# A change to a kernel

A Trainium2 kernel in Tile. Each change is traced through the code before it is run; then its result is given, and at the end why.

## The inputs

From the reference program:

~~~python
D_MODEL = 1024
BATCH = 1
SEQ = 256
DEPTH = 1
CHUNK = 64
SG_BLOCK = 128
A_WIDTH = 1024
A_GROUPS = 8
A_GROUP_DIM = A_WIDTH // A_GROUPS
B_WIDTH = 1024
B_GROUPS = 8
CONV_WIDTH = 3
D_FF = 4 * D_MODEL
N_BRANCHES = 2
EPS = 1e-6
IN_COLS = 2 * A_WIDTH + 3 * B_WIDTH + N_BRANCHES * D_MODEL
D_MIX = D_MODEL
D_MLSTM = D_MIX // 2
D_MOBA = D_MIX - D_MLSTM
MLSTM_HEADS = 4
MLSTM_HEAD_DIM = D_MLSTM // MLSTM_HEADS
MLSTM_CHUNK = 64
CONV_WIDTH_2 = 4
MOBA_HEADS = 8
MOBA_HEAD_DIM = D_MOBA // MOBA_HEADS
MOBA_BLOCK = 256
MOBA_TOPK = 3
MOBA_Q_CHUNK = 32
N_GROUPS = 4
EXPERTS_PER_GROUP = 8
N_EXPERTS = N_GROUPS * EXPERTS_PER_GROUP
EXPERT_TOPK = 2
D_EXPERT = 512
MOE_ROW_BLOCK = 256
IN_COLS_2 = 4 * D_MLSTM + 2 * MLSTM_HEADS + 3 * D_MOBA
_drawn_inputs = setup_inputs
def setup_inputs(seed=0):
    out = dict(first_inputs(seed))
    for name, value in second_inputs(seed + 1).items():
        if name != "x":
            out[name + "_2"] = value
    return out
def setup_inputs(seed=0):
    import zlib
    import numpy as np
    out = dict(_drawn_inputs(seed))
    spreads = {}
    factors = {'b_gate': 8.0,
     'b_ada_2': 2.906,
     'g_norm1_2': 8.0,
     'b_conv_2': 8.0,
     'g_mlstm_head_2': 8.0,
     'g_norm2_2': 5.031,
     'b_router_group_2': 8.0,
     'b_router_expert_2': 8.0,
     'g_final_2': 2.86}
    for name, (base, spread) in spreads.items():
        noise = np.random.default_rng([zlib.crc32(name.encode()), seed]).standard_normal(out[name].shape)
        drawn = base * np.exp(spread * noise) if base else spread * noise
        out[name] = __import__('jax').numpy.asarray(drawn.astype(out[name].dtype))
    for name, factor in factors.items():
        out[name] = (out[name] * factor).astype(out[name].dtype)
    return out
~~~

## The kernel

This version passes the check below. Parts that the changes do not touch are left out, as marked.

~~~python
from contextlib import ExitStack
import concourse.bass as bass
import concourse.tile as tile
from concourse import mybir
from concourse._compat import with_exitstack
F32 = mybir.dt.float32
F32R = mybir.dt.float32r
I32 = mybir.dt.int32
U32 = mybir.dt.uint32
AF = mybir.ActivationFunctionType
OP = mybir.AluOpType
AX = mybir.AxisListType
PSUM = bass.MemoryType.PSUM
EPS = 1e-6
D = 1024
T = 256
NE = 32
NP = NE // 2
CAP = 64
NR = 40
NB = 4
PL = 1
PRM = {}
# ... lines 24 to 28 left out
NPRM = _off
CST = {}
# ... lines 31 to 35 left out
NCST = _off
class Half:
    def __init__(self, src, users, pieces):
        self.src, self.users, self.pieces = src, users, pieces
        self.tile = self.mate = None
    @property
    def v(self):
        return self.tile.rearrange("p (k c) -> p k c", k=4)
class Group:
    def __init__(self, slot, mode, act, k0, banks, first, last, evac):
        self.slot, self.nk, self.mode, self.act = slot, 4 * len(slot), mode, act
        self.k0, self.banks, self.first, self.last, self.evac = k0, banks, first, last, evac
# ... lines 48 to 50 left out
def tile_fused(ctx: ExitStack, tc: tile.TileContext, I, out, dbg=None):
# ... lines 52 to 54 left out
    cp = ctx.enter_context(tc.tile_pool(name="const", bufs=1))
    ap_ = ctx.enter_context(tc.tile_pool(name="acts", bufs=1))
    wp = ctx.enter_context(tc.tile_pool(name="wring", bufs=1))
    cv = ctx.enter_context(tc.tile_pool(name="conv", bufs=1))
    tp = ctx.enter_context(tc.tile_pool(name="tmp", bufs=4))
    sm = ctx.enter_context(tc.tile_pool(name="small", bufs=2))
    pp = ctx.enter_context(tc.tile_pool(name="psum", bufs=1, space=PSUM))
    ctx.enter_context(tc.manual_schedule())
    def dump(name, t):
        if name in dbg:
            sp.dma_start(dbg[name], t)
    def bank(i):
        return pp.tile([128, 512], F32, tag=f"P{i}", name=f"P{i}")
    def big(tag, shape, dt=F32):
        return ap_.tile(list(shape), dt, tag=tag, name=tag)
    def tmp(shape=(128, 2, 256), dt=F32):
        return tp.tile(list(shape), dt, tag="t", name="t")
    def small(shape, dt=F32, name="s", bufs=2):
        return sm.tile(list(shape), dt, tag=name, name=name, bufs=bufs)
    def v2(ps):
        return ps.rearrange("p (j t) -> p j t", j=2)
    cst = cp.tile([128, NCST], F32, name="cst")
    prm = cp.tile([128, NPRM], F32, name="prm")
    xT = big("X", (128, 8, 256))
    area_c = big("C", (128, 8 * 259))
    wlo_all = [cv.tile([128, 2, 2, 512], F32R, tag=f"WL{i}", name="wlo") for i in range(2)]
    rw = cp.tile([128, 8, NR], F32, name="rw")
    brow = cp.tile([128, NR], F32, name="brow")
    misc = cp.tile([128, 4], F32, name="misc")
# ... lines 84 to 87 left out
    sc_ = cp.tile([128, 8], F32, name="sc")
    mod = cp.tile([128, 48], F32, name="mod")
    G1 = cp.tile([128, 8], F32, name="G1")
    G2 = cp.tile([128, 8], F32, name="G2")
    gq = cp.tile([128, 8, 2], F32, name="gq")
    def C(n):
        o, w = CST[n]
        return cst[:, o:o + w]
    ident, tri, iota = C("ident"), C("tri"), C("iota")
    ones = C("ones").to_broadcast([128, 128])
    def V(n, i):
        return prm[:, PRM[n] + i:PRM[n] + i + 1]
    def pv(n):
        return prm[:, PRM[n]:PRM[n] + 8]
    def modv(i):
        return mod[:, 8 * i:8 * i + 8]
# ... lines 104 to 106 left out
    def issue(tag, pl=wp):
        if state["next"] >= len(loads):
            free.append((tag, pl))
            return
        s = loads[state["next"]]
        state["next"] += 1
        fill(s, tag, pl)
    def fill(s, tag, pl, also=()):
        s.tile = pl.tile([128, 2048], F32, tag=tag, name=tag)
# ... lines 116 to 128 left out
    def use(s):
        s.users -= 1
        if s.users == 0:
            issue(s.tag, s.pool)
    def add_slot(src, users, pieces=1):
        s = [Half(src[i], users, pieces) for i in range(2)]
        loads.extend(s)
        return s
    steps = []
    convd = {}
    late = []
    def fn(f, *a):
        steps.append(("f", lambda: f(*a)))
    def group(g, hooks=None):
        hooks = hooks or {}
        for kp in range(g.nk // 2):
            steps.append(("u", g, kp))
            for f in hooks.get(kp, ()):
                steps.append(("f", f))
    def conv(j, units):
# ... lines 149 to 156 left out
        hi = cv.tile([128, 2, 512], F32R, tag="whi", name="whi", bufs=NB)
# ... lines 158 to 200 left out
    def split(*parts):
        for hi, lo, src in parts:
            act.activation(hi, src, AF.Copy)
        for hi, lo, src in parts:
            dve.tensor_tensor(lo, src, hi.bitcast(F32), op=OP.subtract)
    def half_of(name, m, t):
        return A[name][0][:, m:m + 2, :], A[name][1][:, m:m + 2, :], t
    def newton(y, v, w, iters):
        a = small([128, w], name=f"nwa{w}")
        b = small([128, w], name=f"nwb{w}")
        for _ in range(iters):
            dve.tensor_tensor(a, y, y, op=OP.mult)
            dve.scalar_tensor_tensor(b, a, -0.5, v, op0=OP.mult, op1=OP.mult)
            dve.scalar_tensor_tensor(y, b, 1.5, y, op0=OP.add, op1=OP.mult)
# ... lines 215 to 227 left out
    def diag(r):
        dg = tmp((128, 2, 128))
        for n in range(2):
            dve.tensor_scalar(dg[:, n, :], ident, r[:, n:n + 1], None, op0=OP.mult)
        return dg
    def bcast_tok(r, b, dg=None):
        dg = dg or diag(r)
        ps = bank(b)
        pe.matmul(ps[:, 0:256], ones, dg.rearrange("p n t -> p (n t)"), start=True, stop=True)
        return ps[:, 0:256]
    def keep(ps):
        act.activation(rb1, ps, AF.Copy)
        return rb1
    def tok_mm(ps, sq, k, rhs, first, last):
        for n in range(2):
            pe.matmul(ps[:, n * 128:(n + 1) * 128], sq[:, n * 128:(n + 1) * 128], rhs,
                      start=first and n == 0, stop=last, skip_group_check=True)
    def mean_eps(ps, scale, eps, name):
        v = small([128, 2], name=name)
        dve.tensor_scalar(v, ps[:, 0:256:128], scale, eps, op0=OP.mult, op1=OP.add)
        return v
    def mac(e, y, z, w):
        if e is pool:
            pool.tensor_scalar(pmac, z, w, None, op0=OP.mult)
            pool.tensor_tensor(y, y, pmac, op=OP.add)
        else:
            dve.scalar_tensor_tensor(y, z, w, y, op0=OP.mult, op1=OP.add)
    A = {}
    st = {}
    def pair(tag, name):
        A[name] = tuple(big(f"{tag}{i}", (128, 8, 256), F32R) for i in range(2))
    def h_of(n):
        return lambda: A[n]
    MM = [0, 1, 2]
    mmi = [0]
    def mmb(n=2):
        r = []
        for _ in range(n):
            r.append(MM[mmi[0] % len(MM)])
            mmi[0] += 1
        return r
# ... lines 269 to 271 left out
        def op(k):
            w = s[k // 4].v[:, k % 4, :]
            if k == 0:
                dve.tensor_scalar(adac, w, sc_[:, 0:1], None, op0=OP.mult)
            else:
                dve.scalar_tensor_tensor(adac, w, sc_[:, k:k + 1], adac, op0=OP.mult, op1=OP.add)
            if k % 4 == 3:
                use(s[k // 4])
        def turn():
            sl["ar"] = small([128, 4, 4], name="ar", bufs=1)
            t = tmp((128, 16, 32))
            dve.transpose(t.rearrange("p b c -> p (b c)"), adac)
            dve.tensor_reduce(sl["ar"].rearrange("p f q -> p (f q)"), t, AX.X, OP.add)
        def fin():
            ps = bank(3)
            for q in range(4):
                pe.matmul(ps[32 * q:32 * q + 32, 0:4], C("sel"), sl["ar"][:, :, q], start=True, stop=True,
                          skip_group_check=True, tile_position=(0, 32 * q))
            ba = PRM["bada"]
            dve.tensor_tensor(mod[:, 4 * i:4 * i + 4], ps[:, 0:4], prm[:, ba + 4 * i:ba + 4 * i + 4], op=OP.add)
        return [(s[k // 4], lambda k=k: op(k)) for k in range(8)] + [(s[1], turn, 1), (s[1], lambda: None, 1), (s[1], fin)]
    def ada_pe(i, r):
        if (i, r) == (4, 0):
            st["adaps"] = bank(3)
        ps = st["adaps"]
        s = sl["ada", i][r]
        for q in range(4):
            k = 4 * r + q
            pe.matmul(ps[32 * q:32 * q + 32, :], cwin[:, k, 31 - i:63 - i], s.v[:, q, :], start=(i, r) == (4, 0),
                      stop=(i, r) == (5, 1), skip_group_check=True, tile_position=(0, 32 * q))
        use(s)
    def ada_pe_out1():
        st["adasb"] = tmp((128, 512))
        act.activation(st["adasb"], st["adaps"], AF.Copy)
    def ada_pe_out2(b):
        po = bank(b)
        for f in range(4):
            pe.matmul(po[:, f * 32:(f + 1) * 32], st["adasb"][:, f * 128:(f + 1) * 128], C("sel"),
                      start=f == 0, stop=True, skip_group_check=True)
        ba = PRM["bada"]
        o = po[:, 0:128].rearrange("p (f i) -> p i f", f=4)[:, 4:6, :]
        dve.tensor_tensor(mod[:, 16:24].rearrange("p (i f) -> p i f", f=4), o,
                          prm[:, ba + 16:ba + 24].rearrange("p (i f) -> p i f", f=4), op=OP.add)
# ... lines 315 to 333 left out
    def ev_xs(ch):
        def f(ps):
            if ch == 0:
                st["zx"] = area_c[:, 0:8 * 258].rearrange("p (k t) -> p k t", k=8)
                pool.memset(st["zx"][:, :, 0:2], 0.0)
            for j in range(2):
                m = 4 * ch + 2 * j
                dve.tensor_tensor(st["zx"][:, m:m + 2, 2:258], v2(ps[j]),
                                  st["rxb"][:, None, :].to_broadcast([128, 2, 256]), op=OP.mult)
        return f
# ... lines 344 to 359 left out
    def ev_u(ch):
        def f(ps):
            if ch == 0:
                pair("E", "a")
            ts = [tmp() for j in range(2)]
            for j, t in enumerate(ts):
                act.activation(t, v2(ps[j]), AF.Gelu)
            for j, t in enumerate(ts):
                m = 4 * ch + 2 * j
                dve.tensor_tensor(t, t, st["mx"][:, m:m + 2, :], op=OP.mult)
            split(*(half_of("a", 4 * ch + 2 * j, t) for j, t in enumerate(ts)))
        return f
# ... lines 372 to 386 left out
    def ev_sig(ch, tag, name, off):
        def f(ps):
            if ch == 0:
                st[name] = big(tag, (128, 8, 256))
            for m4 in range(4):
                m = 4 * ch + m4
                act.activation(st[name][:, m, :], ps[m4 // 2][:, (m4 % 2) * 256:(m4 % 2 + 1) * 256], AF.Sigmoid,
                               bias=V("bgate", off + m))
        return f
    def ev_bg(ch):
        def f(ps):
            if ch == 0:
                pair("F", "c")
            ts = [tmp() for j in range(2)]
            for j, t in enumerate(ts):
                m = 4 * ch + 2 * j
                dve.tensor_tensor(t, v2(ps[j]), st["y"][:, m:m + 2, :], op=OP.mult)
            split(*(half_of("c", 4 * ch + 2 * j, t) for j, t in enumerate(ts)))
        return f
    def ev_pa(ch):
        def f(ps):
            for j in range(2):
                m = 4 * ch + 2 * j
                s = st["sga"][:, m:m + 2, :]
                dve.tensor_tensor(s, v2(ps[j]), s, op=OP.mult)
        return f
    def ev_pb(ch):
        def f(ps):
            if ch == 0:
                pair("H", "m")
            ts = [tmp() for j in range(2)]
            for j, t in enumerate(ts):
                m = 4 * ch + 2 * j
                dve.tensor_tensor(t, v2(ps[j]), st["sgb"][:, m:m + 2, :], op=OP.mult)
                dve.tensor_tensor(t, t, st["sga"][:, m:m + 2, :], op=OP.add)
            split(*(half_of("m", 4 * ch + 2 * j, t) for j, t in enumerate(ts)))
        return f
# ... lines 424 to 447 left out
    def ff_norm1():
        ps = bank(4)
        for j in range(2):
            tok_mm(ps, st["sqs"][:, j, :], j, ones, j == 0, j == 1)
        st["rff"] = rsqrt(mean_eps(ps, 1.0 / D, EPS, "msff"), 2, True)
    def ff_norm2():
        st["rffb"] = keep(bcast_tok(st["rff"], 5, st["dg"]))
    def ev_f1(c):
        def f(ps):
            if c == 0:
                st["z"] = [big(f"H{i}", (128, 2, 4, 256), F32R) for i in range(2)]
            t4 = st["z"][c % 2]
            A["z", c] = (t4[:, 0], t4[:, 1])
            ts = [tmp() for j in range(2)]
            for j, t in enumerate(ts):
                dve.scalar_tensor_tensor(t, v2(ps[j]), 0.0, st["rffb"][:, None, :].to_broadcast([128, 2, 256]),
                                         op0=OP.max, op1=OP.mult)
            for t in ts:
                act.activation(t, t, AF.Square)
            split(*(half_of(("z", c), 2 * j, t) for j, t in enumerate(ts)))
        return f
    def ev_f2(ps):
        st["sq2"] = big("E0", (128, 8, 256))
        for j in range(2):
            x2 = xT[:, 2 * j:2 * j + 2, :]
            dve.tensor_tensor(x2, v2(ps[j]), x2, op=OP.add)
            act.activation(st["sq2"][:, 2 * j:2 * j + 2, :], x2, AF.Square)
    def ev_f2m(m, ps):
        x2 = xT[:, 4 + m, :]
        dve.tensor_tensor(x2, ps, x2, op=OP.add)
        act.activation(st["sq2"][:, 4 + m, :], x2, AF.Square)
        for k in {0: (), 2: (0, 1, 2, 4), 1: (3, 6), 3: (5,)}[m]:
            bn_sum(k)
    def g1_prep():
        pool.memset(gq, 1.0)
        dve.tensor_tensor(gq[:, :, 0], pv("gfin"), pv("gfin"), op=OP.mult)
        dve.tensor_scalar(gq[:, :, 0], gq[:, :, 0], EPS, None, op0=OP.add)
        dve.scalar_tensor_tensor(G1, modv(1), 1.0, pv("g1"), op0=OP.add, op1=OP.mult)
        dve.tensor_tensor(G1, G1, pv("gfin"), op=OP.mult)
    def bn_sum(m):
        if m == 0:
            st["psR"] = bank(4)
        for n in range(2):
            pe.matmul(st["psR"][:, n * 128:(n + 1) * 128], st["sq2"][:, m, n * 128:(n + 1) * 128],
                      gq[:, m, None, :].to_broadcast([128, 64, 2]), start=m == 0 and n == 0, stop=m == 7,
                      skip_group_check=True)
    def bn_r(i):
        v = small([128, 2], name="msR")
        dve.tensor_scalar(v, st["psR"][:, i:256:128], 1.0 / D, (EPS * EPS, EPS)[i], op0=OP.mult, op1=OP.add)
        st["R", i] = rsqrt(v, 2, True)
    def bn_hn():
# ... lines 499 to 501 left out
        for k in range(9):
# ... lines 503 to 510 left out
            if k in (2, 4):
                conv(late[0], units)
                late.pop(0)
    def bn_xb1():
        st["r1b"] = keep(bcast_tok(st["R", 1], 4, st["dg"]))
    def bn_xb2(k0):
        for k in range(k0, k0 + 4):
            dve.scalar_tensor_tensor(xT[:, k, :], xT[:, k, :], V("gfin", k), st["r1b"], op0=OP.mult, op1=OP.mult)
    def conv_gates(j):
        hi = cv.tile([128, 8, 128], F32R, tag="whi", name="whi", bufs=NB)
        lo = wlo_all[(j + shift) % NB // 2][:, (j + shift) % 2].rearrange("p a (b c) -> p (a b) c", c=128)
        pool.memset(hi.bitcast(F32), 0.0)
        pool.memset(lo.bitcast(F32), 0.0)
        g = gw.rearrange("p (k a c) -> p k a c", k=8, a=2)
        h4 = hi[:, :, 0:64].rearrange("p k (a c) -> p k a c", a=2)[:, :, :, 0:4]
        l4 = lo[:, :, 0:64].rearrange("p k (a c) -> p k a c", a=2)[:, :, :, 0:4]
        act.activation(h4, g, AF.Copy)
        dve.tensor_tensor(l4, g, h4.bitcast(F32), op=OP.subtract)
        return hi, lo
# ... lines 530 to 542 left out
    def gate_chain():
# ... lines 544 to 547 left out
        act.activation(ab, ab, AF.Exp, scale=-1.0)
        act.activation(ab, ab, AF.Ln, bias=1.0)
        dve.tensor_scalar(mn, gf, 0.0, None, op0=OP.min)
        dve.tensor_tensor(mn, mn, ab, op=OP.subtract)
        o = tmp()
        on, cf = o[0:4, 0, :], o[0:4, 1, :]
        dve.memset(on, 1.0)
        dve.tensor_tensor_scan(cf, on, mn, 0.0, op0=OP.mult, op1=OP.add)
# ... lines 556 to 558 left out
        dve.tensor_tensor_scan(b_, on, a_, 0.0, op0=OP.mult, op1=OP.max)
# ... lines 560 to 562 left out
    def gate_tr():
        a_, b_, nm = st["rows"]
        ps = bank(3)
        for i, r in ((0, a_), (1, nm)):
            for n in range(2):
                c = 8 * i + 4 * n
                pe.transpose(ps[:, c:c + 4], r[:, n * 128:(n + 1) * 128], ident[0:4, 0:4])
        aT = small([128, 8], name="aT")
        act.activation(aT, ps[:, 0:8], AF.Copy)
        st["aT"], st["enp"] = aT, ps
# ... lines 573 to 588 left out
    def gate_exp():
        st["en"] = small([128, 8], name="en")
        act.activation(st["en"], st["enp"][:, 8:16], AF.Exp)
        for h in range(4):
            w = st["sc"][:, h, :]
            act.activation(w, w, AF.Exp, scale=-1.0)
            wv = w.rearrange("p (b t) -> p b t", b=3)[:, 0::2, :]
            pool.affine_select(wv, wv, pattern=[[0, 2], [1, 128]], compare_op=OP.is_ge, fill=0.0,
                               base=0, channel_multiplier=-1)
    def ev_qk(ch):
        def f(ps):
            if ch == 0:
                st["zq"] = area_c[:, 0:8 * 259].rearrange("p (k t) -> p k t", k=8)
                pool.memset(st["zq"][:, :, 0:3], 0.0)
                st["qk"] = big("B", (128, 8, 256))
            zq = st["zq"]
            for j in range(2):
                m = 4 * ch + 2 * j
                act.activation(zq[:, m:m + 2, 3:259], v2(ps[j]), AF.Copy)
            for m in range(4 * ch, 4 * ch + 4):
                e = pool if m % 4 == 3 else dve
                y = st["qk"][:, m, :]
                e.tensor_scalar(y, zq[:, m, 3:259], V("wconv", 24 + m), V("bconv", m), op0=OP.mult, op1=OP.add)
                for k in (2, 1, 0):
                    mac(e, y, zq[:, m, k:k + 256], V("wconv", 8 * k + m))
        return f
    def qk_silu(ch):
        for j in range(2):
            y = st["qk"][:, 4 * ch + 2 * j:4 * ch + 2 * j + 2, :]
            act.activation(y, y, AF.Silu)
    def ev_vm(ps):
        st["vo"] = big("D", (128, 2, 1024))
        hq = [big(f"H{i}", (128, 2, 1024)) for i in range(2)]
        st["hq"] = [hq[i // 2][:, i % 2] for i in range(4)]
        vm = st["vo"][:, 0].rearrange("p (n d) -> p n d", n=2)
        for n in range(2):
            act.activation(vm[:, n, :], ps[n], AF.Copy)
    def ev_om(ps):
        for i in range(2):
            t = big(f"E{i}", (128, 2, 4, 256), F32R)
            A["mix", i] = (t[:, 0], t[:, 1])
        so = st["vo"][:, 1].rearrange("p (m t) -> p m t", m=4)
        for j in range(2):
            act.activation(so[:, 2 * j:2 * j + 2, :], v2(ps[j]), AF.Sigmoid)
        ts = [tmp() for j in range(2)]
        for h in range(4):
            dve.scalar_tensor_tensor(ts[h // 2][:, h % 2], st["hq"][3][:, h * 256:(h + 1) * 256], V("gml", h),
                                     so[:, h, :], op0=OP.mult, op1=OP.mult)
        split(*(half_of(("mix", 0), 2 * j, t) for j, t in enumerate(ts)))
    def ev_a(i, scale):
        def f(ps):
            o = st["hq"][i].rearrange("p (m c) -> p m c", m=2)
            for j in range(2):
                act.activation(o[:, j, :], ps[j], AF.Copy, scale=scale)
        return f
    vm = lambda: st["vo"][:, 0].rearrange("p (n d) -> p n d", n=2)
    numS = lambda: st["hq"][3].rearrange("p (h t) -> p h t", h=4)
    def ml_s(h, b):
        ps = bank(b)
        q, k = st["qk"][:, h, :], st["qk"][:, 4 + h, :]
        pe.matmul(ps[:, 0:256], k[:, 0:128], q, start=True, stop=True, skip_group_check=True)
        pe.matmul(ps[:, 256:384], k[:, 128:256], q[:, 128:256], start=False, stop=True, skip_group_check=True)
        w = st["sc"][:, h, :]
        dve.scalar_tensor_tensor(w, ps[:, 0:384], 128 ** -0.5, w, op0=OP.mult, op1=OP.mult)
    def ml_num(hh, b, bd):
        ps = bank(b)
        pd = bank(bd)
        st["num", hh], st["den", hh] = ps, pd
        for j in range(2):
            h = 2 * hh + j
            w = st["sc"][:, h, :]
            o = ps[:, j * 256:(j + 1) * 256]
            pe.matmul(o, vm()[:, 0, h * 128:(h + 1) * 128], w[:, 0:256], start=j == 0, stop=False,
                      skip_group_check=True)
            pe.matmul(o[:, 128:256], vm()[:, 1, h * 128:(h + 1) * 128], w[:, 256:384], start=False, stop=True,
                      skip_group_check=True)
        for j in range(2):
            h = 2 * hh + j
            w = st["sc"][:, h, :]
            pe.matmul(pd[:, j * 128:(j + 1) * 128], w[:, 0:128], ones, start=j == 0, stop=True, skip_group_check=True)
            o = pd[:, 256 + j * 128:256 + (j + 1) * 128]
            pe.matmul(o, w[:, 128:256], ones, start=False, stop=False, skip_group_check=True)
            pe.matmul(o, w[:, 256:384], ones, start=False, stop=True, skip_group_check=True)
        pv_ = ps.rearrange("p (j t) -> p j t", j=2)
        act.activation(numS()[:, 2 * hh:2 * hh + 2, :], pv_, AF.Copy)
        sq = tmp()
        act.activation(sq, pv_, AF.Square)
        st["sqm", hh] = sq
        if hh == 0:
            st["dn"] = small([128, 2, 4], name="dn")
        dn = st["dn"][:, :, 2 * hh:2 * hh + 2]
        d = pd[:, 0:512:128].rearrange("p (n j) -> p n j", n=2)
        e = st["en"].rearrange("p (n h) -> p n h", n=2)[:, :, 2 * hh:2 * hh + 2]
        dve.scalar_tensor_tensor(dn, d, -1.0, e, op0=OP.mult, op1=OP.max)
        dve.tensor_tensor(dn, d, dn, op=OP.max)
    def ml_ssq(hh, b):
        ps = bank(b)
        sq = st["sqm", hh]
        for j in range(2):
            for n in range(2):
                c = n * 256 + j * 128
                pe.matmul(ps[:, c:c + 128], sq[:, j, n * 128:(n + 1) * 128], ones, start=j == 0 and n == 0, stop=True,
                          skip_group_check=True)
        if hh == 0:
            st["vq"] = small([128, 2, 4], name="vq")
        dve.tensor_scalar(st["vq"][:, :, 2 * hh:2 * hh + 2], ps[:, 0:512:128].rearrange("p (n j) -> p n j", n=2),
                          1.0 / 128, None, op0=OP.mult)
    def ml_scale():
        v = st["vq"].rearrange("p n h -> p (n h)")
        dn = st["dn"].rearrange("p n h -> p (n h)")
        d2 = small([128, 8], name="d2")
        dve.tensor_tensor(d2, dn, dn, op=OP.mult)
        dve.scalar_tensor_tensor(v, d2, EPS, v, op0=OP.mult, op1=OP.add)
        st["rm"] = rsqrt(v, 8)
    def ml_rows(b):
        ps = bank(b)
        for n in range(2):
            pe.transpose(ps[0:4, n * 128:(n + 1) * 128], st["rm"][:, 4 * n:4 * n + 4], ident)
        r = tmp()
        st["srow"] = r[0:4, 0, :]
        act.activation(st["srow"], ps[0:4, 0:256], AF.Copy)
    def ml_fin(hh, b):
        ps = bank(b)
        for j in range(2):
            h = 2 * hh + j
            pe.matmul(ps[:, j * 256:(j + 1) * 256], ident[0:4, h:h + 1].to_broadcast([4, 128]), st["srow"],
                      start=j == 0, stop=True, skip_group_check=True)
        ns = numS()[:, 2 * hh:2 * hh + 2, :]
        dve.tensor_tensor(ns, ps.rearrange("p (j t) -> p j t", j=2), ns, op=OP.mult)
    amask = C("amask")
    def at_s(m, b0, b1):
        qT = st["hq"][0].rearrange("p (m t) -> p m t", m=4)[:, m, :]
        kT = st["hq"][1].rearrange("p (m t) -> p m t", m=4)[:, m, :]
        if m == 0:
            st["sm0"] = area_c[:, 0:5 * 384].rearrange("p (h s) -> p h s", h=5)
            st["sm1"] = big("B", (128, 3, 384))
        mx = small([128, 2, 3], name="mx", bufs=4)
        pss = []
        for hh, b in ((0, b0), (1, b1)):
            r = slice(64 * hh, 64 * hh + 64)
            ps = bank(b)
            pe.matmul(ps[:, 0:256], qT[r, 128:256], kT[r, :], start=True, stop=True, skip_group_check=True)
            pe.matmul(ps[:, 256:384], qT[r, 0:128], kT[r, 0:128], start=False, stop=True, skip_group_check=True)
            dg = ps[:, 128:384].rearrange("p (b t) -> p b t", b=2)
            dve.tensor_tensor(dg, dg, amask[:, None, :].to_broadcast([128, 2, 128]), op=OP.add)
            dve.tensor_reduce(mx[:, hh, :], ps[:, 0:384].rearrange("p (b t) -> p b t", b=3), AX.X, OP.max)
            pss.append(ps)
        dve.tensor_tensor(mx[:, :, 1], mx[:, :, 0], mx[:, :, 1], op=OP.max)
        dve.tensor_scalar(mx, mx, -1.0, None, op0=OP.mult)
        st["s", m] = (pss, mx)
    def at_e(m):
        pss, mx = st["s", m]
        sums = small([128, 2, 2], name="sums", bufs=4)
        sms = []
        for hh, ps in enumerate(pss):
            h = 2 * m + hh
            s = st["sm0"][:, h, :] if h < 5 else st["sm1"][:, h - 5, :]
            for n, c in ((0, slice(0, 256)), (1, slice(256, 384))):
                act.activation(s[:, c], ps[:, c], AF.Exp, bias=mx[:, hh, n + 1:n + 2], accum_out=sums[:, hh, n:n + 1])
            sms.append(s)
        st["p", m] = (sms, sums)
    def at_n(m):
        sms, sums = st["p", m]
        dve.reciprocal(sums, sums)
        for hh, s in enumerate(sms):
            e = pool if hh else dve
            for n, c in ((0, slice(0, 256)), (1, slice(256, 384))):
                e.tensor_scalar(s[:, c], s[:, c], sums[:, hh, n:n + 1], None, op0=OP.mult)
        st["p", m] = sms
    def at_t(m, b0, b1):
        st["pT", m] = []
        for hh, b in ((0, b0), (1, b1)):
            s = st["p", m][hh]
            ps = bank(b)
            pe.transpose(ps[:, 0:128], s[:, 256:384], ident)
            pe.transpose(ps[:, 128:256], s[:, 0:128], ident)
            pe.transpose(ps[:, 256:384], s[:, 128:256], ident)
            if hh:
                act.activation(s, ps[:, 0:384], AF.Copy)
            else:
                dve.tensor_copy(s, ps[:, 0:384])
            st["pT", m].append(s)
    def at_o(m, b):
        va = st["hq"][2].rearrange("p (n c) -> p n c", n=2)
        ps = bank(b)
        for hh in range(2):
            t = st["pT", m][hh]
            r = slice(64 * hh, 64 * hh + 64)
            c = slice(m * 128 + 64 * hh, m * 128 + 64 * hh + 64)
            pe.matmul(ps[r, 0:256], va[:, 0, c], t[:, 0:256], start=True, stop=False, skip_group_check=True,
                      tile_position=(0, 64 * hh))
            pe.matmul(ps[r, 128:256], va[:, 1, c], t[:, 256:384], start=False, stop=True, skip_group_check=True,
                      tile_position=(0, 64 * hh))
        split((A["mix", 1][0][:, m, :], A["mix", 1][1][:, m, :], ps[:, 0:256]))
    def ev_wo2(m, ps):
        if m == 0:
            st["sqx"] = [tmp() for j in range(4)]
        dve.scalar_tensor_tensor(xT[:, m, :], ps, modv(2)[:, m:m + 1], xT[:, m, :], op0=OP.mult, op1=OP.add)
        act.activation(st["sqx"][m // 2][:, m % 2, :], xT[:, m, :], AF.Square)
    def rt_sum(k):
        if k == 0:
            st["psl"] = bank(3)
        ps = st["psl"]
        for n in range(2):
            t = slice(n * 128, (n + 1) * 128)
            pe.matmul(ps[:, n * NR:(n + 1) * NR], xT[:, k, t], rw[:, k, :], start=k == 0 and n == 0, stop=k == 7,
                      skip_group_check=True)
        for n in range(2):
            t = slice(n * 128, (n + 1) * 128)
            pe.matmul(ps[:, 2 * NR + n:2 * NR + n + 1], st["sqx"][k // 2][:, k % 2, t], C("ones"),
                      start=False, stop=k == 7, skip_group_check=True)
    def mm_last(g, w):
        ahi, alo = g.act()
        for m in (0, 2, 1, 3):
            o = g.prev.ps[m // 2][:, (m % 2) * 256:(m % 2 + 1) * 256]
            c = slice(m * 128, (m + 1) * 128)
            for k in range(4):
                whi, wlo = w[k // 2]
                for i, (x, a) in enumerate(((whi, ahi), (whi, alo), (wlo, ahi))):
                    pe.matmul(o, x[:, k % 2, c], a[:, k, :], start=False, stop=k == 3 and i == 2, skip_group_check=True)
            g.evac(m, o)
    def ev_ch1(m, ps):
        ev_wo2(4 + m, ps)
        for k in {0: (0, 1), 2: (2, 3, 4), 1: (6,), 3: (5, 7)}[m]:
            rt_sum(k)
    def rt_bias():
        ps = bank(6)
        for k in range(8):
            pe.matmul(ps[:, 0:NR], modv(3)[:, k:k + 1].to_broadcast([128, 128]), rw[:, k, :], start=k == 0, stop=k == 7)
        st["psb"] = ps
    def rt_prep():
        dve.tensor_tensor(brow, st["psb"][:, 0:NR], brow, op=OP.add)
        dve.tensor_tensor(rw, rw, G2[:, :, None].to_broadcast([128, 8, NR]), op=OP.mult)
    def table(f):
        act.activation(small([128, 1], name="sq0"), C("ones"), f)
    I128 = [128, 2, 32]
    def router():
        ps = st["psl"]
        v = small([128, 2], name="msx")
        dve.tensor_scalar(v, ps[:, 2 * NR:2 * NR + 2], 1.0 / D, EPS, op0=OP.mult, op1=OP.add)
        r = rsqrt(v, 2, True)
        accs = [bank(4 + i) for i in range(4)]
        ht = big("E1", (128, 2, D))
        for q in range(4):
            n = q // 2
            for i in range(4):
                k = 4 * (q % 2) + i
                pe.matmul(accs[q][:, i * 128:(i + 1) * 128], xT[:, k, n * 128:(n + 1) * 128], ident,
                          start=i == 0, stop=False, skip_group_check=True)
            act.activation(ht[:, n, (q % 2) * 512:(q % 2 + 1) * 512], accs[q], AF.Copy, scale=r[:, n:n + 1])
        issue("X", ap_)
        rt = tmp((128, 512))
        lg = rt[:, 0:2 * NR].rearrange("p (n e) -> p n e", n=2)
        le, A1, A2, Am = (rt[:, 80 + 64 * i:144 + 64 * i].rearrange("p (n e) -> p n e", n=2) for i in range(4))
        dve.tensor_tensor(lg, ps[:, 0:2 * NR].rearrange("p (n e) -> p n e", n=2),
                          r[:, :, None].to_broadcast([128, 2, NR]), op=OP.mult)
        dve.tensor_tensor(lg, lg, brow[:, None, :].to_broadcast([128, 2, NR]), op=OP.add)
        g8 = small([128, 2, 8], name="g8", bufs=1)
        gx = small([128, 2, 8], U32, name="gx", bufs=1)
        e8 = small([128, 2, 8], name="e8", bufs=1)
        ex = small([128, 2, 8], U32, name="ex", bufs=1)
        for n in range(2):
            dve.max(g8[:, n, :], lg[:, n, 0:8])
        for n in range(2):
            dve.max_index(gx[:, n, :], g8[:, n, :], lg[:, n, 0:8])
        dve.tensor_tensor(le, C("grp32")[:, None, :].to_broadcast(I128), gx[:, :, 0:1].to_broadcast(I128),
                          op=OP.not_equal)
        dve.scalar_tensor_tensor(le, le, -1e30, lg[:, :, 8:NR], op0=OP.mult, op1=OP.add)
        for n in range(2):
            dve.max(e8[:, n, :], le[:, n, :])
        for n in range(2):
            dve.max_index(ex[:, n, :], e8[:, n, :], le[:, n, :])
        for i, a in enumerate((A1, A2)):
            dve.tensor_tensor(a, C("iota32")[:, None, :].to_broadcast(I128), ex[:, :, i:i + 1].to_broadcast(I128),
                              op=OP.is_equal)
        dve.tensor_tensor(Am, A1, A2, op=OP.add)
        pr = bank(3)
        pe.matmul(pr[:, 0:32], tri, Am[:, 0, :], start=True, stop=True, skip_group_check=True)
        pe.matmul(pr[:, 32:64], ones, Am[:, 0, :], start=False, stop=False, skip_group_check=True)
        pe.matmul(pr[:, 32:64], tri, Am[:, 1, :], start=False, stop=True, skip_group_check=True)
        rk = cp.tile(I128, F32, name="rk")
        dve.tensor_tensor(rk, pr[:, 0:64].rearrange("p (n e) -> p n e", n=2), Am, op=OP.mult)
        st.update(ht=ht, rk=rk, g8=g8, lg=lg, e8=e8, A1=A1, A2=A2, Am=Am, accs=accs)
    def route_weights():
        g8, lg, e8 = st["g8"], st["lg"], st["e8"]
        ng = small([128, 2], name="ng", bufs=1)
        dve.tensor_scalar(ng, g8[:, :, 0], -1.0, None, op0=OP.mult)
        sg = small([128, 2], name="sg", bufs=1)
        jk = small([128, 2, 8], name="jk", bufs=1)
        for n in range(2):
            act.activation(jk[:, n, :], lg[:, n, 0:8], AF.Exp, bias=ng[:, n:n + 1], accum_out=sg[:, n:n + 1])
        dl = small([128, 2], name="dl", bufs=1)
        dve.tensor_tensor(dl, e8[:, :, 1], e8[:, :, 0], op=OP.subtract)
        act.activation(dl, dl, AF.Exp)
        w1 = small([128, 2], name="w1", bufs=1)
        w2 = small([128, 2], name="w2", bufs=1)
        dve.scalar_tensor_tensor(w1, dl, 1.0, sg, op0=OP.add, op1=OP.mult)
        dve.reciprocal(w1, w1)
        dve.tensor_tensor(w2, w1, dl, op=OP.mult)
        wt = cp.tile(I128, F32, name="wt")
        for n in range(2):
            dve.tensor_scalar(wt[:, n, :], st["A1"][:, n, :], w1[:, n:n + 1], None, op0=OP.mult)
            dve.scalar_tensor_tensor(wt[:, n, :], st["A2"][:, n, :], w2[:, n:n + 1], wt[:, n, :], op0=OP.mult, op1=OP.add)
        st["wt"] = wt
        pc = bank(3)
        for n in range(2):
            pe.matmul(pc[:, 0:32], ones, st["Am"][:, n, :], start=n == 0, stop=n == 1)
        cm = small([128, 1], name="cm", bufs=1)
        dve.tensor_reduce(cm, pc[:, 0:32], AX.X, OP.max)
        ci = small([128, 1], I32, name="ci", bufs=1)
        dve.tensor_copy(ci, cm)
        st["cnt"] = ci
    adaq = []
    nhg = [0]
    ADA_AT = {8: 0, 11: 1, 14: 2, 17: 3, 20: 6, 23: 7, 25: 8, 28: 9, 30: 10, 32: 11}
    nslot = [0]
    def next_slot(*a):
        i = ADA_AT.get(nslot[0])
        if i is not None:
            adaq.extend(ada_ops(i))
        nslot[0] += 1
        return add_slot(*a)
    def add_group(slot, mode, actn, evac, hooks=None):
        group(Group(slot, mode, h_of(actn), 0, mmb(), True, True, evac), hooks)
    def both(slots, mode, actn, ev, hooks=None):
        for ch in range(2):
            add_group(slots(ch), mode, actn, ev(ch), (hooks or {}).get(ch))
    def s_in(g):
        return lambda ch: next_slot(I["w_in"][g, ch], 2, 2 if g == 1 else 1)
    def s_sq(n):
        return lambda ch: next_slot(I[n][ch], 2)
    gv = [Group(s_in(1)(ch), "T", h_of("xg"), 0, ([0, 1], [2, 4])[ch], True, True, None) for ch in range(2)]
    group(gv[0])
    group(gv[1], {3: [lambda: x_ss()]})
    gx = [Group(s_in(4)(ch), "F", h_of("xg"), 0, ([5, 6], [2, 3])[ch], True, True, None) for ch in range(2)]
    group(gx[0], {0: [lambda: st.update(dg=diag(st["rx"])), lambda: ev_v(0)(gv[0].ps)],
                  1: [lambda: ev_v(1)(gv[1].ps)], 2: [lambda: x_bc()], 3: [lambda: ev_xs(0)(gx[0].ps)]})
    group(gx[1], {0: [lambda: x_h(0)], 1: [lambda: x_h(2)],
                  2: [lambda: x_h(4), lambda: mix(0), lambda: mix(1)],
                  3: [lambda: x_h(6), lambda: mix(2), lambda: mix(3)]})
    MM[:] = [0, 1, 4, 5, 6, 7, 2]
    both(s_in(0), "F", "h", ev_u, {0: {0: [lambda: ev_xs(1)(gx[1].ps)]}})
    both(s_in(3), "F", "h", ev_cg)
    fn(lambda: st.update(ada=True))
    both(s_in(5), "F", "h", lambda ch: ev_sig(ch, "D", "sga", 0))
    both(s_in(2), "F", "h", ev_bg)
    both(s_sq("w_proj_a"), "F", "a", ev_pa)
    both(s_in(6), "F", "h", lambda ch: ev_sig(ch, "B", "sgb", 8))
    both(s_sq("w_proj_b"), "F", "c", ev_pb)
    fn(lambda: st.update(ada=False))
    both(s_sq("w_out"), "F", "m", ev_wo)
    MM[:] = [0, 1, 2]
    mmi[0] = 0
    acc = {}
    def f1(c, hooks=None):
        add_group(next_slot(I["w_ff1"][c], 2), "F", "xg", ev_f1(c), hooks)
    def f2(c):
        s = next_slot(I["w_ff2"][c], 2)
        for ch in range(2):
            g = Group([s[ch]], "L" if (c, ch) == (7, 1) else "F", h_of(("z", c)), 0, [4 + 2 * ch, 5 + 2 * ch], c == 0,
                      c == 7, (ev_f2, ev_f2m)[ch])
            g.prev = acc.get(ch)
            acc[ch] = g
            group(g)
    g0 = Group(next_slot(I["w_ff1"][0], 2), "F", h_of("xg"), 0, [6, 7], True, True, None)
    group(g0, {1: [ff_norm1], 2: [lambda: st.update(dg=diag(st["rff"]))]})
    f1(1, {0: [ff_norm2, lambda: ev_f1(0)(g0.ps)]})
    for c in range(8):
        if c == 6:
            fn(g1_prep)
        if 0 < c < 7:
            f1(c + 1)
        f2(c)
        if c == 0:
            fn(lambda: st.update(ada=True))
    for i in (4, 5):
        sl["ada", i] = add_slot(I["w_ada"][i], 1)
    sl["q"] = add_slot(I["w_in2"][0], 2)
    fn(ada_pe, 4, 0)
    fn(bn_sum, 7)
    fn(bn_r, 0)
    fn(ada_pe, 4, 1)
    fn(ada_pe, 5, 0)
    fn(bn_hn)
    fn(ada_pe, 5, 1)
    fn(rt_bias)
    fn(ada_pe_out1)
    fn(bn_r, 1)
    fn(table, AF.Ln)
    fn(lambda: st.update(dg=diag(st["R", 1])))
    def s_2(i):
        return add_slot(I["w_in2"][i], 2)
    def g2_prep():
        dve.scalar_tensor_tensor(G2, modv(4), 1.0, pv("g2"), op0=OP.add, op1=OP.mult)
    add_group(sl["q"], "F", "hn", ev_qk(0), {
        2: [bn_xb1, lambda: ada_pe_out2(3)], 3: [g2_prep, rt_prep]})
    steps.append(("u", Gates, 0))
    add_group(s_2(1), "F", "hn", ev_qk(1), {
        1: [gate_tr], 2: [gate_w], 3: [gate_exp]})
    add_group(s_2(2), "T", "hn", ev_vm, {
        0: [lambda: qk_silu(0)], 1: [lambda: qk_silu(1), lambda: bn_xb2(0)], 2: [lambda: bn_xb2(4)],
        3: [lambda: ml_s(0, 6), lambda: ml_s(1, 7)]})
    add_group(s_2(4), "F", "hn", ev_a(0, 0.125), {
        0: [lambda: ml_s(2, 3), lambda: ml_s(3, 4)], 1: [lambda: issue("M", ap_), lambda: dump("xb", xT)],
        2: [lambda: ml_num(0, 5, 6)], 3: [lambda: ml_num(1, 7, 3)]})
    add_group(s_2(5), "F", "hn", ev_a(1, 1.0), {
        0: [lambda: ml_ssq(0, 4)], 1: [lambda: ml_ssq(1, 5), ml_scale], 3: [lambda: ml_rows(6)]})
    add_group(s_2(3), "F", "hn", ev_om, {
        0: [lambda: ml_fin(0, 7), lambda: ml_fin(1, 3), lambda: at_s(0, 4, 5)], 1: [lambda: at_e(0), lambda: at_s(1, 6, 7)],
        2: [lambda: at_n(0), lambda: at_e(1), lambda: at_s(2, 3, 4)],
        3: [lambda: at_n(1), lambda: at_e(2), lambda: at_s(3, 5, 6), lambda: issue("H0", ap_)]})
    add_group(s_2(6), "T", "hn", ev_a(2, 1.0), {
        0: [lambda: at_n(2), lambda: at_e(3)], 1: [lambda: at_t(0, 7, 3), lambda: at_n(3)],
        2: [lambda: at_t(1, 4, 5)], 3: [lambda: at_t(2, 6, 7)]})
    wb = [[0, 1], [2, 7]]
    prev = {}
    def ev_ch0(ps):
        for m in range(4):
            ev_wo2(m, ps[m // 2][:, (m % 2) * 256:(m % 2 + 1) * 256])
    for h in range(2):
        s = add_slot(I["w_out2"][h], 2)
        for ch in range(2):
            last = (h, ch) == (1, 1)
            g = Group([s[ch]], "L" if last else "F", h_of(("mix", h)), 0, wb[ch], h == 0, h == 1,
                      (ev_ch0, ev_ch1)[ch] if h else None)
            g.prev = prev.get(ch)
            prev[ch] = g
            group(g, {
                (0, 0): {0: [lambda: issue("F0", ap_), lambda: issue("F1", ap_), lambda: at_t(3, 3, 4),
                             lambda: at_o(0, 5)],
                         1: [lambda: issue("C", ap_), lambda: at_o(1, 6), lambda: at_o(2, 3)]},
                (0, 1): {0: [lambda: at_o(3, 4), lambda: issue("H1", ap_), lambda: issue("B", ap_),
                             lambda: issue("D", ap_)], 1: [lambda: issue("E0", ap_)]},
                (1, 0): {0: [lambda: table(AF.Sqrt)], 1: [lambda: issue("WL0", cv)]},
                (1, 1): {}}[h, ch])
    fn(issue, "WL1", cv)
    fn(router)
    for p in range(NP):
        for nm in ("w_gate", "w_up", "w_down"):
            hv = [[Half(I[nm][e][i], 1, 1) for i in range(2)] for e in (2 * p, 2 * p + 1)]
            sl[nm, 2 * p], sl[nm, 2 * p + 1] = hv
            loads.extend(hv[j][i] for i in range(2) for j in range(2))
    last = loads[-2:]
    last[0].mate, last[1].mate = last[1], last[0]
    dve.memset(warm, 0.0)
    pw = bank(7)
    for i in range(4):
        pe.matmul(pw[:, 0:448], warm[:, 0:128], warm, start=True, stop=True)
    sp.dma_start(prm, I["prm"])
    state["next"] = 2
    for i in range(2):
        fill(loads[i], f"w{i}", wp, [(xT[:, 4 * i + 2 * q:4 * i + 2 * q + 2, :],
                                      I["xT"][:, 4 * i + 2 * q:4 * i + 2 * q + 2, :]) for q in range(2)])
    for i in range(2, 6):
        issue(f"w{i}")
    xtok = big("B", (128, 2, D))
    for n in range(2):
        sp.dma_start(xtok[:, n, :], I["x"][0, n * 128:(n + 1) * 128, :])
    sp.dma_start(cst, I["cst"])
    wb2 = big("E0", (128, 2, 8, 128))
    st["wsT"], st["bsb"] = wb2[:, 0], wb2[:, 1]
    sp.dma_start(wb2[:, 0], I["w_sT"])
    sp.dma_start(wb2[:, 1], I["b_s"].to_broadcast([128, 1024]).rearrange("p (g i) -> p g i", g=8))
    issue("w6")
    issue("w7")
    issue("w8")
    pool.memset(misc, 0.0)
    pool.dma_start(gw, I["w_gates"])
    pool.dma_start(rw, I["w_router"])
    pool.dma_start(brow, I["b_router"].to_broadcast([128, NR]))
    pool.dma_start(misc[0:4, 1:3], I["b_gates"])
    pool.memset(cwin, 0.0)
    act.activation(sc_, pv("c"), AF.Silu)
    pool.tensor_copy(cwin[:, :, 31], sc_)
    pair("F", "xg")
    units = [(s[1], s[2]) for s in steps if s[0] == "u"]
    shift = -len(units) % NB
    def x_g(k0):
        for k in range(k0, k0 + 2):
            hi, lo = A["xg"][0][:, k, :], A["xg"][1][:, k, :]
            act.activation(hi, xT[:, k, :], AF.Copy, scale=V("gmix", k))
            dve.scalar_tensor_tensor(lo, xT[:, k, :], V("gmix", k), hi.bitcast(F32), op0=OP.mult, op1=OP.subtract)
    for i in range(NB):
        conv(i, units)
        x_g(2 * i)
    def x_ss():
        ss = small([128, 2], name="ssx")
        act.activation(area_c[:, 0:D], xtok[:, 0], AF.Square, accum_out=ss[:, 0:1])
        dve.scalar_tensor_tensor(area_c[:, D:2 * D], xtok[:, 1], 1.0, xtok[:, 1], op0=OP.mult, op1=OP.mult,
                                 accum_out=ss[:, 1:2])
        vx = small([128, 2], name="msx0")
        dve.tensor_scalar(vx, ss, 1.0 / D, EPS, op0=OP.mult, op1=OP.add)
        st["rx"] = rsqrt(vx, 2)
    def x_bc():
        st["rxb"] = keep(bcast_tok(st["rx"], 3, st["dg"]))
        pool.memset(st["wsT"][64:128, :, 0:64], 0.0)
        pair("H", "h")
    def x_h(k0):
        for k in range(k0, k0 + 2, 2):
            t = tmp()
            pool.tensor_tensor(t, xT[:, k:k + 2, :], st["rxb"][:, None, :].to_broadcast([128, 2, 256]), op=OP.mult)
            for i in range(2):
                hi = A["h"][0][:, k + i, :]
                act.activation(hi, t[:, i, :], AF.Copy, scale=V("gmix", k + i))
                dve.scalar_tensor_tensor(A["h"][1][:, k + i, :], t[:, i, :], V("gmix", k + i), hi.bitcast(F32),
                                         op0=OP.mult, op1=OP.subtract)
    j = 0
    for s in steps:
        if s[0] == "u":
            unit_mm(j, units)
            if s[1].mode == "L":
                late.append(j + NB)
            else:
                conv(j + NB, units)
            j += 1
            for i in range(1 if s[1].last else 2):
                if st.get("ada") and adaq and adaq[0][0].tile is not None:
                    a = adaq.pop(0)
                    a[1]()
                    if len(a) > 2:
                        break
        else:
            s[1]()
    assert not adaq
    oot, xt, yw, g2row = (cv.tile([128, 1024], F32, tag="whi", name="whi", bufs=NB) for i in range(4))
    oo, ow, owT = oot[:, 0:256], oot[:, 256:512], [oot[:, 512:768], oot[:, 768:1024]]
    xt = xt.rearrange("p (k t) -> p k t", k=8)
    accs = st["accs"]
    def slots(v):
        return v.rearrange("p (n e s) -> p n e s", n=2, e=2)
    def onehot(p):
        for n in range(2):
            dve.tensor_tensor(slots(oo)[:, n], iota[:, None, :].to_broadcast([128, 2, 64]),
                              st["rk"][:, n, 2 * p:2 * p + 2, None].to_broadcast([128, 2, 64]), op=OP.is_equal)
            if CAP < 64:
                dve.memset(slots(oo)[:, n, :, CAP:], 0.0)
    def weighted(p):
        for n in range(2):
            pool.tensor_tensor(slots(ow)[:, n], slots(oo)[:, n],
                               st["wt"][:, n, 2 * p:2 * p + 2, None].to_broadcast([128, 2, 64]), op=OP.mult)
    def gather(q, b):
        ps = bank(b)
        for i in range(4):
            k = 4 * q + i
            for n in range(2):
                pe.matmul(ps[:, i * 128:(i + 1) * 128], st["ht"][:, n, k * 128:(k + 1) * 128],
                          oo[:, n * 128:(n + 1) * 128], start=i == 0 and n == 0, stop=n == 1, skip_group_check=True)
        for i in range(4):
            k = 4 * q + i
            o, p_, g, s = xt[:, k, :], ps[:, i * 128:(i + 1) * 128], G2[:, k:k + 1], modv(3)[:, k:k + 1]
            if q:
                act.activation(o, p_, AF.Identity, bias=s, scale=g)
            else:
                dve.tensor_scalar(o, p_, g, s, op0=OP.mult, op1=OP.add)
    def row_of(cols, dst, b):
        for c in range(2):
            dg = tmp((128, 4, 128))
            for i in range(4):
                k = 4 * c + i
                dve.tensor_scalar(dg[:, i, :], ident, cols[:, k:k + 1], None, op0=OP.mult)
            ps = bank(b[c])
            pe.matmul(ps, ones, dg.rearrange("p k f -> p (k f)"), start=True, stop=True)
            act.activation(dst[:, c * 512:(c + 1) * 512], ps, AF.Copy)
    def up(p, nm, i, ps):
        es = (2 * p, 2 * p + 1)
        for k in range(4 * i, 4 * i + 4):
            for j, e in enumerate(es):
                pe.matmul(ps[64 * j:64 * j + 64, :], xt[:, k, 64 * j:64 * j + 64], sl[nm, e][i].v[:, k % 4, :],
                          start=k == 0, stop=k == 7, skip_group_check=True, tile_position=(0, 64 * j))
        for e in es:
            use(sl[nm, e][i])
    def turn_weights(p):
        po = bank(1)
        for n in range(2):
            pe.transpose(po[:, n * 128:(n + 1) * 128], ow[:, n * 128:(n + 1) * 128], ident)
        act.activation(owT[p % 2], po[:, 0:256], AF.Copy)
    def turn_hidden(hs, hT):
        ph = bank(0)
        for k in range(4):
            pe.transpose(ph[:, k * 128:(k + 1) * 128], hs[:, k * 128:(k + 1) * 128], ident)
        dve.tensor_copy(hT.rearrange("p k s -> p (k s)"), ph)
    def down(p, hT, c, cs=slice(0, 512)):
        es = (2 * p, 2 * p + 1)
        py = bank(2 + c)
        for k in range(4):
            for j, e in enumerate(es):
                pe.matmul(py[64 * j:64 * j + 64, cs], hT[:, k, 64 * j:64 * j + 64], sl["w_down", e][c].v[:, k, cs],
                          start=k == 0, stop=k == 3, skip_group_check=True, tile_position=(0, 64 * j))
        o = slice(512 * c + cs.start, 512 * c + cs.stop)
        dve.tensor_tensor(yw[:, o], py[:, cs], g2row[:, o], op=OP.mult)
    def combine(p, c, cs=slice(0, 512)):
        for n in range(2):
            pe.matmul(accs[2 * n + c][:, cs], owT[p % 2][:, n * 128:(n + 1) * 128],
                      yw[:, 512 * c + cs.start:512 * c + cs.stop], start=False, stop=p == NP - 1, skip_group_check=True)
    def overflow():
        cnt = nc.values_load(st["cnt"][0:1, 0:1], min_val=0, max_val=T)
        with tc.If(cnt > CAP):
            tg, pl = free[6]
            t = pl.tile([128, 2048], F32, tag=tg, name=tg)
            rk2, wt2 = (t[:, 64 * i:64 * i + 64].rearrange("p (n e) -> p n e", n=2) for i in range(2))
            dve.tensor_copy(rk2, st["rk"])
            dve.tensor_copy(wt2, st["wt"])
            with tc.For_i(0, NE, 1) as ei:
                wts = []
                for i, nm in enumerate(("w_gate", "w_up", "w_down")):
                    for hf in range(2):
                        tg, pl = free[2 * i + hf]
                        w = pl.tile([128, 2048], F32, tag=tg, name=tg)
# ... lines 1197 to 1250 left out
    for p in range(NP):
# ... lines 1252 to 1271 left out
        if p == NP - 2:
            tg, pl = free.pop()
            gfrow = pl.tile([128, 2048], F32, tag=tg, name=tg)
# ... lines 1275 to 1281 left out
        if last:
            tg, pl = free.pop()
            hT = pl.tile([128, 4, 128], F32, tag=tg, name=tg)
# ... lines 1285 to 1301 left out
    yg = pl.tile([128, 2, D], F32, tag=tg, name=tg)
# ... lines 1303 to 1329 left out
def layout(inputs):
    import numpy as np
    f = {k: np.asarray(v) for k, v in inputs.items()}
    def kpc(w):
        n = w.shape[1] // 512
        return np.ascontiguousarray(w.reshape(2, 4, 128, n, 512).transpose(3, 0, 2, 1, 4)).reshape(n, 2, 128, 2048)
    def rows(w):
        n = w.shape[0] // 512
        return np.ascontiguousarray(w.reshape(n, 4, 128, 2, 512).transpose(0, 3, 2, 1, 4)).reshape(n, 2, 128, 2048)
    def col(v):
        return np.asarray(v).reshape(-1, 128).T
# ... lines 1341 to 1351 left out
    a["w_router"] = np.ascontiguousarray(np.concatenate(
        [f["w_router_group_2"][0], np.zeros((D, 4), np.float32), f["w_router_expert_2"][0]],
        axis=1).reshape(8, 128, NR).transpose(1, 0, 2))
    a["b_router"] = np.concatenate([f["b_router_group_2"][0], np.full(4, -1e30, np.float32),
                                    f["b_router_expert_2"][0]]).reshape(1, NR)
    a["b_gates"] = np.ascontiguousarray(f["b_gates_2"][0].reshape(2, 4).T)
    a["w_sT"] = np.ascontiguousarray(f["w_s"][0].transpose(2, 0, 1))
# ... lines 1359 to 1383 left out
def kernel(**inputs):
# ... lines 1385 to 1388 left out
    for name, a in layout(inputs).items():
        arrays[f"in_{name}_dram"] = a
        aps[name] = nc.dram_tensor(f"in_{name}_dram", a.shape, mybir.dt.from_np(a.dtype), kind="ExternalInput").ap()
    out = nc.dram_tensor("out_0_dram", (1, T, D), F32, kind="ExternalOutput").ap()
# ... lines 1393 to 1397 left out
~~~

## The check

Each version is built for the chip and then run in the instruction-level simulator with its race detector on. The run must end, and the outputs must be finite and agree with the reference within bounds. A version can fail by a data race, a semaphore race, a deadlock, NaN or inf, wrong values, a read of memory that it has not written, or a refusal by the build. The simulator fills memory that was never written with NaN and refuses most reads of bytes that still belong to an earlier tile. Tile gives a tile its slot at its first write; tiles of one tag take their slots in the order in which the code first writes them, while other ready work may be reordered; a deadlock over slots is found when the kernel is built. The race detector takes semaphore waits and drains, with what follows from them, as order. Queue order serves between TensorE's matmuls and transposes, except in the row-tile case below; on another engine it does not order a compute instruction's write after an earlier compute instruction's read, whatever the distance. It also counts as data races, when nothing orders them, two engines on one PSUM bank and 32-partition quadrant, reads included; two matmuls from different row tiles of one tiling mode into one bank and quadrant; and two Pool instructions in which different Q7 cores both read or both write the same 16 partitions, the cores being counted from each operand's start partition. A wait on an engine's compute instruction covers its earlier compute instructions. Most reads of SBUF or PSUM bytes last written under another tensor's name are refused, padding included.

## Change 1, to the kernel above

~~~diff
--- before.py
+++ after.py
@@ -816,8 +816,9 @@
         for k in range(8):
             pe.matmul(ps[:, 0:NR], modv(3)[:, k:k + 1].to_broadcast([128, 128]), rw[:, k, :], start=k == 0, stop=k == 7)
         st["psb"] = ps
+    def rt_brow():
+        dve.tensor_tensor(brow, st["psb"][:, 0:NR], brow, op=OP.add)
     def rt_prep():
-        dve.tensor_tensor(brow, st["psb"][:, 0:NR], brow, op=OP.add)
         dve.tensor_tensor(rw, rw, G2[:, :, None].to_broadcast([128, 8, NR]), op=OP.mult)
     def table(f):
         act.activation(small([128, 1], name="sq0"), C("ones"), f)
@@ -974,19 +975,19 @@
     fn(rt_bias)
     fn(ada_pe_out1)
     fn(bn_r, 1)
-    fn(table, AF.Ln)
+    fn(act.preload_act_table_set, "natural_log_exp_and_others")
     fn(lambda: st.update(dg=diag(st["R", 1])))
     def s_2(i):
         return add_slot(I["w_in2"][i], 2)
     def g2_prep():
         dve.scalar_tensor_tensor(G2, modv(4), 1.0, pv("g2"), op0=OP.add, op1=OP.mult)
     add_group(sl["q"], "F", "hn", ev_qk(0), {
-        2: [bn_xb1, lambda: ada_pe_out2(3)], 3: [g2_prep, rt_prep]})
+        2: [bn_xb1, lambda: ada_pe_out2(3), rt_brow]})
     steps.append(("u", Gates, 0))
     add_group(s_2(1), "F", "hn", ev_qk(1), {
         1: [gate_tr], 2: [gate_w], 3: [gate_exp]})
     add_group(s_2(2), "T", "hn", ev_vm, {
-        0: [lambda: qk_silu(0)], 1: [lambda: qk_silu(1), lambda: bn_xb2(0)], 2: [lambda: bn_xb2(4)],
+        0: [lambda: qk_silu(0)], 1: [lambda: qk_silu(1), lambda: bn_xb2(0)], 2: [lambda: bn_xb2(4), g2_prep, rt_prep],
         3: [lambda: ml_s(0, 6), lambda: ml_s(1, 7)]})
     add_group(s_2(4), "F", "hn", ev_a(0, 0.125), {
         0: [lambda: ml_s(2, 3), lambda: ml_s(3, 4)], 1: [lambda: issue("M", ap_), lambda: dump("xb", xT)],
~~~

### Trace

1. Hunks in order.
 - `rt_prep` is split. New `rt_brow` does the `brow` add from `st["psb"]` (PSUM tag P6), and `rt_prep` keeps only the `rw` scaling by `G2`.
 - `fn(table, AF.Ln)` becomes `fn(act.preload_act_table_set, "natural_log_exp_and_others")`. One 128x1 `sq0` tile and its ACTIVATE go.
 - In the `sl["q"]` group, hook 2 gains `rt_brow` and hook 3 (`g2_prep, rt_prep`) goes.
 - In the `ev_vm` group, hook 2 gains `g2_prep, rt_prep` after `bn_xb2(4)`.

2. Are the operands of `rt_brow` written before it? `rt_bias` runs as `fn(rt_bias)` before the q group: eight matmuls into `ps[:, 0:NR]` of `bank(6)`, k=0 with start, k=7 with stop, then `st["psb"] = ps`. `brow` is filled by `pool.dma_start(brow, ...)` in the prologue. The add has one PSUM input of 40 fp32 columns and one SBUF input, both from partition 0, which is legal for DVE. It moves only from the tail of hook 3 to the tail of hook 2, so both writers still precede it.

3. Does bank 6 change hands sooner or later than its reader? The next printed first write of tag P6 is `ml_s(0, 6)` in hook 3 of the `ev_vm` group. The groups here cycle `MM[:] = [0, 1, 2]`; `ada_pe_out2(3)` takes bank 3 and `bn_xb1` bank 4. The reader of the old P6 tile now comes one unit earlier, so its release can only move forward. `mm_gates`, `gate_chain` and `gate_w` are partly left out, but `Gates` is stepped after the q group, hence after the reader in either version. No slot cycle arises from this tag: the release depends on `rt_bias` and the one DVE add.

4. Does `rt_brow` as the third entry of hook 2 meet a bank conflict? `ada_pe_out2(3)` ends with a DVE add from bank 3; `rt_brow` follows on DVE against bank 6. PE has finished bank 6 by the dependency on `rt_bias`, and other PE work there is on different banks, so no pair of engines shares bank and quadrant.

5. Who needs `G2` before its new place? Printed readers are `rt_prep`, `gather` (`G2[:, k:k + 1]`), and possibly left-out uses in the expert loop. `gather` runs after all steps. `bn_hn` is left out in part, but stood before `g2_prep` in the passing order too, so it could not take a value from it. In the new hook list `g2_prep` stands directly before `rt_prep`, giving write then read of `G2`, both DVE, with Tile tracking the read-after-write. The Trainium skill's VectorE page warns that DRAIN alone does not make that safe; the tile dependency supplies the wait.

6. Is `modv(4)`, columns 32 to 39 of `mod`, complete and unchanged by then? Entries `25: 8, 28: 9` in `ADA_AT` place its writers in `adaq`, which is popped in the step loop. The read is now two groups and a gate unit later, so anything finished before stays finished. `ada_pe_out2` writes columns 16:24, disjoint from it. `pv("g2")` comes from `prm`, loaded once.

7. Is `rw` scaled too late or too early? `rt_bias` must read raw `rw`; it is traced earlier, and the later DVE write has a tracked write-after-read against PE. `rt_sum` must read scaled `rw`; it runs from `ev_ch1` in the last w_out2 group, long after vm hook 2. Sequence: raw read, scale once, eight `rt_sum` trips k=0, middle and 7. `tensor_tensor` on 128x8x40 is done in place with equal patterns, as before.

8. Does `xT` ordering change? `bn_xb2(4)` writes `xT[:, 4:8]` just ahead of `g2_prep`, touching neither `G2` nor `rw`. `ml_s` in hook 3 depends on bank 6, `qk` and `sc`, none written by the moved pair. DVE is merely delayed.

9. What replaces the dummy Ln? The removed ACTIVATE wrote an `sq0` value nobody reads, and `table(AF.Sqrt)` still has its own tile. The set name is one the Trainium skill's ScalarE page lists as holding both exp and ln. `gate_chain` then runs Exp and Ln, and `gate_exp` Exp. That page also warns that an absent function yields garbage, but states that the back end loads before each activation needing one, so `Silu` or `Sigmoid` later is covered. Whether the method accepts a set name in this form is not shown; `fn` only passes the string at step time.

10. Weighing: all moved reads keep their writers ahead and their overwriters behind. The riskiest moved access is the `rw` scaling, closed by `rt_sum` being reached only from `ev_ch1`. The remaining doubt is the unseen preload call. The forecast is a pass.

Verdict before the run: it passes the check (chance of passing: 86 in 100).

### Result

The version passed the check.

## Why change 1 passed

A near version deadlocked:

~~~text
DeadlockException: Deadlock detected!
Tile P6_5194 (needed by I-5195, InstMatmult from kernel.py::580) is waiting for a slot of tag 'P6' (without tag= or offset=, a tile's tag is its name) of pool 'psum' (bufs=1); all of that tag's slots are held by P6_4876.
Tile w8_5249 (needed by I-5250, InstDMACopy from kernel.py::126) is waiting for a slot of tag 'w8' (without tag= or offset=, a tile's tag is its name) of pool 'wring' (bufs=1); all of that tag's slots are held by w8_4712.
If the tiles on a line above must be live at the same time, raise bufs= for their tag or give some of them another tag.
  line 1393, in kernel: with tile.TileContext(nc) as tc:
~~~

From that version to this one:

~~~diff
--- before.py
+++ after.py
@@ -817,6 +817,7 @@
             pe.matmul(ps[:, 0:NR], modv(3)[:, k:k + 1].to_broadcast([128, 128]), rw[:, k, :], start=k == 0, stop=k == 7)
         st["psb"] = ps
+    def rt_brow():
+        dve.tensor_tensor(brow, st["psb"][:, 0:NR], brow, op=OP.add)
     def rt_prep():
-        dve.tensor_tensor(brow, st["psb"][:, 0:NR], brow, op=OP.add)
         dve.tensor_tensor(rw, rw, G2[:, :, None].to_broadcast([128, 8, NR]), op=OP.mult)
     def table(f):
@@ -982,5 +983,5 @@
         dve.scalar_tensor_tensor(G2, modv(4), 1.0, pv("g2"), op0=OP.add, op1=OP.mult)
     add_group(sl["q"], "F", "hn", ev_qk(0), {
-        2: [bn_xb1, lambda: ada_pe_out2(3)]})
+        2: [bn_xb1, lambda: ada_pe_out2(3), rt_brow]})
     steps.append(("u", Gates, 0))
     add_group(s_2(1), "F", "hn", ev_qk(1), {
~~~

`rt_bias` writes its sums into `bank(6)`, and tag P6 has `bufs=1`, so the next P6 tile needs the `brow` add, the last reader of `st["psb"]`, to have run. The fragile point is where that reader stands when the `rw` scaling moves to hook 2 of the `ev_vm` group.

`rt_brow` keeps the add in hook 2 of the `sl["q"]` group, before `Gates` and the `s_2(1)` group. In the passing kernel `rt_prep` in hook 3 of the same group did this.

In the near version the add stayed inside `rt_prep`. Its printed lines show no `rt_brow`, so P6 stayed held into the later group. The message says that a P6 tile needed by I-5195, a matmul from kernel.py::580, waits for the slot held by P6_4876. Line 580 falls in the left-out lines between `gate_tr` and `gate_exp`, likely `gate_w`, hook 2 of `s_2(1)`; P6_4876 is likely `rt_bias`'s tile. The matmul comes before the add that would free its bank. The waiting w8 DMA is likely a consequence.

The rule, from the message: a one-slot tag is not granted until its holder is released. The build found the deadlock, so no program reached a chip.

The trace in hindsight. Step 3 decided it: the `brow` reader moves from hook 3 to hook 2, so P6 is released no later than in the passing kernel. It rested partly on left-out code: it named `ml_s(0, 6)` as the next printed P6 write, while the near run shows an earlier one in the unprinted lines.

Step 10 called the `rw` scaling the riskiest moved access; the near run shows that the place of the `brow` add, which governs the P6 release, deserved at least as much weight, though in this version that add moves earlier.

The result settles step 9's doubt: the build accepts the preload call with that set name, and the simulator ran it. What the table load does on a chip was not run.

To carry over. When a change moves an operation that reads a PSUM tile of a one-slot tag, find the next first write of that tag in code order, left-out helpers included, and keep the last read ahead of it.
